# A change to a kernel

A Trainium2 kernel in raw Bass. Each change is traced through the code before it is run; then its result is given, and at the end why.

## The inputs

From the reference program:

~~~python
D_MODEL = 1024
BATCH = 1
SEQ = 256
DEPTH = 2
N_META = 16
DEEPNORM_ALPHA = (2 * DEPTH) ** 0.25
DEEPNORM_BETA = (8 * DEPTH) ** -0.25
LN_EPS = 1e-5
RG_WIDTH = 1344
RG_BLOCKS = 8
RG_BLOCK_W = RG_WIDTH // RG_BLOCKS
RG_CONV_W = 4
RG_C = 8.0
GLA_HEADS = 4
GLA_DK = D_MODEL // 2 // GLA_HEADS
GLA_DV = D_MODEL // GLA_HEADS
GLA_QK = GLA_HEADS * GLA_DK
GLA_VD = GLA_HEADS * GLA_DV
GLA_RANK = 16
GLA_TAU = 16.0
GLA_CHUNK = 64
GLA_PAD = (-N_META) % GLA_CHUNK
D_FF = 3584
N_EXPERTS = 8
TOP_K = 2
N_REC = (DEPTH + 1) // 2
N_GLA = DEPTH // 2
DEPTH_2 = 1
CHUNK = 64
Q_BLOCK = 128
EPS = 1e-6
MLA_HEADS = 8
MLA_NOPE = 64
MLA_ROPE = 32
MLA_QK = MLA_NOPE + MLA_ROPE
MLA_V = 64
MLA_Q_LORA = 384
MLA_KV_LORA = 256
ROPE_THETA = 10000.0
DIFF_HEADS = 4
DIFF_HEAD_DIM = 64
DIFF_V = 2 * DIFF_HEAD_DIM
REL_BUCKETS = 32
REL_MAX_DIST = 128
MIX_WIDTH = MLA_HEADS * MLA_V + DIFF_HEADS * DIFF_V
IN_WIDTH = sum(IN_WIDTHS)
IN_SPLITS = np.cumsum(IN_WIDTHS)[:-1].tolist()
N_GROUPS = 4
def setup_inputs(seed=0):
    out = dict(first_inputs(seed))
    for name, value in second_inputs(seed + 1).items():
        if name != "x":
            out[name + "_2"] = value
    return out
def setup_inputs(seed=0):
    import zlib
    import numpy as np
    out = dict(_drawn_inputs(seed))
    spreads = {}
    factors = {'rg_b_gates': 8.0,
     'gla_b_gate': 3.771,
     'gla_norm_g': 8.0,
     'b_ada_2': 2.726,
     'norm1_g_2': 6.603,
     'mla_cq_g_2': 8.0,
     'mla_ckv_g_2': 8.0,
     'mla_q_g_2': 8.0,
     'mla_k_g_2': 8.0,
     'diff_q_g_2': 8.0,
     'diff_k_g_2': 8.0,
     'lambda_q1_2': 8.0,
     'lambda_k1_2': 7.549,
     'lambda_q2_2': 8.0,
     'lambda_k2_2': 5.703,
     'diff_subln_g_2': 4.345,
     'norm2_g_2': 2.77,
     'b_rg_2': 7.099,
     'b_re_2': 8.0}
    for name, (base, spread) in spreads.items():
        noise = np.random.default_rng([zlib.crc32(name.encode()), seed]).standard_normal(out[name].shape)
        drawn = base * np.exp(spread * noise) if base else spread * noise
        out[name] = __import__('jax').numpy.asarray(drawn.astype(out[name].dtype))
    for name, factor in factors.items():
        out[name] = (out[name] * factor).astype(out[name].dtype)
    return out
~~~

## The kernel

This version passes the check below. Parts that the changes do not touch are left out, as marked.

~~~python
from contextlib import ExitStack
import math
import numpy as np
import concourse.bass as bass
from concourse import mybir
F32 = mybir.dt.float32
F32R = mybir.dt.float32r
I32 = mybir.dt.int32
U32 = mybir.dt.uint32
ALU = mybir.AluOpType
ACT = mybir.ActivationFunctionType
AX = mybir.AxisListType
# ... lines 13 to 15 left out
T = 272
CW = 2048
NRAW, NSPL = 4, 3
NRING, CAP = 13, 64
# ... lines 20 to 25 stand in the diff
         (8, 24), (12, 25), (16, 26), (23, 27), (32, 28), (46, 29), (64, 30), (91, 31)]
TILES = [(2, 16, 0), (0, 128, 16), (1, 128, 144)]
# ... lines 28 to 48 left out
    def up(self, *keys, by=1):
        self.n += by
        for key in keys:
            self.value[key] = self.n
        return by
    def label(self, key):
        self.value[key] = self.n
    def at(self, *key):
        return 1 if Sig.counting else self.value[key]
# ... lines 58 to 71 left out
        assert not Sig.counting or key not in self.of, key
# ... lines 73 to 87 left out
class Stream:
    def __init__(self, raw, hi, lo, pe, name=""):
        self.raw, self.hi, self.lo, self.pe, self.name = raw, hi, lo, pe, name
        self.chunks, self.split, self.index, self.stop, self.kept = [], [], {}, None, set()
    def add(self, key, rows, n, pieces, split=True, zero=False, keep=False):
        i = len(self.chunks)
        if keep:
            self.kept.add(i)
        if split:
            self.split.append(i)
        self.index[key] = i
        self.chunks.append((key, rows, n, pieces, len(self.split) - 1 if split else None, zero))
# ... lines 100 to 102 left out
def build(nc, d, out):
# ... lines 104 to 108 left out
    landed = {n: Sig(sem(f"s_{n}_in")) for n in (
        "ident", "x", "vec", "row", "cst", "ln0", "ln1", "ln2", "ln3", "rw1", "rw2", "wgu", "bgr", "ngb", "pos0", "pos1",
        "posr", "relb", "small", "br", "out")}
    M = Stream([Sig(sem(f"s_raw{i}_in")) for i in range(NRAW)], Sig(sem("s_hi")), Sig(sem("s_lo")), pe)
    cst = sb("cst", [128, C_END])
    with ExitStack() as own:
# ... lines 115 to 117 left out
        raw = right("raw", [128, NRAW, CW])
        whi = right("whi", [128, NSPL, CW], F32R)
        wlo = right("wlo", [128, NSPL, CW], F32R)
# ... lines 121 to 125 left out
    ring = right("ring", [128, NRAW + 2 * NSPL, CW])
# ... lines 127 to 146 left out
    def by_rows(w, o, m, n):
        return lambda s: [(s.rearrange("p (k n) -> p k n", k=m), w[:, o:o + n].rearrange("(k p) n -> p k n", p=128))]
    def by_blocks(w, j, p):
        return lambda s: [(s.rearrange("p (i n) -> p i n", i=2), w[2 * p * j:2 * p * j + 2 * p, :].rearrange("(i p) n -> p i n", p=p))]
    w_rg, w_ro, w_gl, w_i2 = d["rg_w_in"][0], d["rg_w_out"][0], d["gla_w_in"][0], d["w_in_2"][0]
    wgt, w_ada = d["rg_w_gates"][0], d["w_ada_2"][0]
    n_ada = iter(range(24))
    def plan_ada(n):
        for _ in range(n):
            j = next(n_ada)
            M.add(("ada", j), 128, CW, by_rows(w_ada, 256 * j, 8, 256), split=False)
# ... lines 158 to 163 left out
        return pieces
# ... lines 165 to 196 stand in the diff
# ... lines 197 to 199 left out
    def plan_first(S, key):
        w_in, w_out = d["moe_w_in"][0], d["moe_w_out"][0]
        def chunk(x, u, nm, gi, j):
# ... lines 203 to 210 left out
            S.add((key, x, nm, gi, j, u), 128, CW, pieces, split=False)
# ... lines 212 to 219 left out
    for j in range(5):
        M.add(("wi", j), 128, CW, by_rows(w_i2, 256 * j, 8, 256))
    for j in range(2):
        M.add(("uq", j), 128, 3 * 384, by_rows(d["w_uq_2"][0], 384 * j, 3, 384))
    M.add(("ukv", 0), 128, 2 * 1024, by_rows(d["w_ukv_2"][0], 0, 2, 1024))
    for j in range(5, 8):
        M.add(("wi", j), 128, CW, by_rows(w_i2, 256 * j, 8, 256))
    M.add(("wi", 8), 128, 8 * 160, by_rows(w_i2, 2048, 8, 160))
    for j in range(4):
        M.add(("wo", j), 128, CW, by_blocks(d["w_o_2"][0], j, 128))
    def plan_pairs(S, key):
        rows_of = lambda w, j, m: (lambda s: [(s.rearrange("p (k n) -> p k n", k=m), w.rearrange("(p k) n -> p k n", p=128)[:, j * m:j * m + m, :])])
        for what, x in moe_order(8, 512):
            for nm, n in (("g", "w_gate_2"), ("u", "w_up_2")) if what == "u" else (("d", "w_down_2"),):
                for j in range(2):
                    for u in range(2):
                        S.add((key, x, nm, j, u), 128, CW, rows_of(d[n][0, 2 * x + u], j, 2 if nm == "d" else 4), split=False)
# ... lines 237 to 260 left out
    at = [0]
# ... lines 262 to 271 left out
    sp = ph("sp", [112, 6, 12])
# ... lines 273 to 276 left out
    R = ph("R", [112, 12, T])
# ... lines 278 to 316 left out
    more1 = ph("more1", [128, NMORE1, CW])
# ... lines 318 to 356 left out
    more = ph("more", [128, 2, CW])
# ... lines 358 to 366 left out
    def weights(e, S, key):
        i = S.index[key]
        _, rows, n, _, s, _ = S.chunks[i]
# ... lines 370 to 374 left out
    def used(S, key):
        return ("used", S.index[key])
    def split_hi(e, S, s):
        if s >= (len(S.split) if S.stop is None else S.stop):
            return
        i = S.split[s]
        _, rows, n, _, _, _ = S.chunks[i]
        e.wait_ge(S.raw[i % NRAW].s, S.raw[i % NRAW].at(i))
        if s >= NSPL:
            e.wait_ge(S.pe.s, S.pe.at("used", S.split[s - NSPL]))
        e.activation(whi[0:rows, s % NSPL, 0:n], raw[0:rows, i % NRAW, 0:n], ACT.Copy).then_inc(S.hi.s, S.hi.up((s,)))
    def split_lo(e, S, s):
        if s >= (len(S.split) if S.stop is None else S.stop):
            return
        i = S.split[s]
        _, rows, n, _, _, _ = S.chunks[i]
        e.wait_ge(S.hi.s, S.hi.at(s))
        e.tensor_tensor(wlo[0:rows, s % NSPL, 0:n], raw[0:rows, i % NRAW, 0:n], whi[0:rows, s % NSPL, 0:n].bitcast(F32),
                        ALU.subtract).then_inc(S.lo.s, S.lo.up((s,)))
# ... lines 394 to 415 left out
    def act_turn(e, key, tiles, nk, hi, gain=None, shift=None, tmp=None):
# ... lines 417 to 436 left out
    def dve_turn(e, key, tiles, nk, hi, lo, gain=None, shift=None, tmp=None):
# ... lines 438 to 459 left out
        for _ in range(3):
# ... lines 461 to 467 left out
        for key in keys:
# ... lines 469 to 473 left out
    def pe_modulation(e, j0, n):
        def columns(j):
            p = bank.take(e, "adac", j)
            e.wait_ge(act.s, act.at("ada_row", j))
            for i in range(2):
                ins = e.matmul(p[:, i:i + 1], ada_row[j % 2][:, 128 * i:128 * i + 128], silo[:, :], start=True, stop=True)
            ins.then_inc(pe.s, pe.up(("adac", j)))
            bank.give(("adac", j), (act, "ada_col", j))
        for j in range(j0, j0 + n):
            w = weights(e, M, ("ada", j)).rearrange("p (k n) -> p k n", k=8)
            p = bank.take(e, "ada", j)
            if j == 0:
                e.wait_ge(act.s, act.at("silc"))
                e.wait_ge(landed["cst"].s, landed["cst"].at("all"))
            for k in range(8):
                a = 32 * (k % 4)
                ins = e.matmul(p[a:a + 32, 0:256], silp[:, k, :], w[:, k, :], start=k < 4, stop=k >= 4)
            ins.then_inc(pe.s, pe.up(("ada", j), used(M, ("ada", j))))
            bank.give(("ada", j), (act, "ada_row", j))
            if j:
                columns(j - 1)
        if j0 + n == 24:
            columns(23)
    def act_modulation(e, j0, n):
        def columns(j):
            e.wait_ge(pe.s, pe.at("adac", j))
            for i in range(2):
                ins = e.activation(modc[:, 2 * j + i:2 * j + i + 1], bank("adac", j)[:, i:i + 1], ACT.Identity,
                                   bias=colA[:, 64 + 2 * j + i:65 + 2 * j + i])
                ins.then_inc(act.s, act.up(("ada_col", j)))
        for j in range(j0, j0 + n):
            e.wait_ge(pe.s, pe.at("ada", j))
            if j >= 2:
                e.wait_ge(pe.s, pe.at("adac", j - 2))
            e.activation(ada_row[j % 2], bank("ada", j)[:, 0:256], ACT.Copy).then_inc(act.s, act.up(("ada_row", j)))
            if j:
                columns(j - 1)
        if j0 + n == 24:
            columns(23)
    def pe_meta_rows(e, p, key, parts):
        i = M.index[key]
        w = raw[0:M.chunks[i][1], i % NRAW, 0:CW].rearrange("p (i n) -> p i n", i=2)
# ... lines 516 to 520 left out
    def dve_ln(e, key, tiles, ready, s, n_split, sums=True):
        e.wait_ge(dve.s, dve.n)
        e.memset(mv[:, :, :], 1.0).then_inc(dve.s, dve.up())
        if sums:
            e.wait_ge(pe.s, pe.at(*ready))
            for t, n, _ in tiles:
                for c in range(4 if t == 2 else 0):
                    a = h[0:n, t, 256 * c:256 * c + 256]
                    e.scalar_tensor_tensor(a, a, ALPHA, bank(key, t)[32 * c:32 * c + n, 0:256], ALU.mult, ALU.add).then_inc(
                        dve.s, dve.up((key, "sum")))
                for q in range(0 if t == 2 else 2):
                    a = h[0:n, t, q * 512:(q + 1) * 512]
                    e.scalar_tensor_tensor(a, a, ALPHA, bank(key, t, q)[0:n, :], ALU.mult, ALU.add).then_inc(dve.s, dve.up((key, "sum")))
        e.wait_ge(dve.s, dve.n)
        for t, n, _ in tiles:
            for q in range(2):
                e.bn_stats(st[0:n, t, q, :], h[0:n, t, q * 512:(q + 1) * 512]).then_inc(dve.s, dve.up())
        e.wait_ge(dve.s, dve.n)
        for t, n, _ in tiles:
            e.bn_aggr(mv[0:n, t, :], st[0:n, t, :, :]).then_inc(dve.s, dve.up())
        e.wait_ge(dve.s, dve.n)
        e.tensor_scalar(rs[:, 0, 0:3], mv[:, :, 1], LN_EPS, None, ALU.add).then_inc(dve.s, dve.up())
        dve_rsqrt(e, rs[:, 1, 0:3], rs[:, 0, 0:3], rtmp[:, 0:3])
        e.wait_ge(dve.s, dve.n)
        e.scalar_tensor_tensor(rs[:, 0, 0:3], mv[:, :, 0], -1.0, rs[:, 1, 0:3], ALU.mult, ALU.mult).then_inc(dve.s, dve.up((key, "stat")))
        for _ in range(n_split):
            split_lo(e, M, s)
            s += 1
        for t, n, _ in tiles:
            a = h[0:n, t, :]
            if t != 0:
                e.tensor_scalar(a, a, mv[0:n, t, 0:1], rs[0:n, 1, t:t + 1], ALU.subtract, ALU.mult).then_inc(dve.s, dve.up((key, "norm")))
        return s
# ... lines 554 to 564 left out
        for t, n, _ in tiles:
# ... lines 566 to 568 left out
        for t, n, _ in tiles:
# ... lines 570 to 576 left out
    rowA, rowB = lnt[:, 1344:1472], lnt[0:18, 1472:1600]
# ... lines 578 to 584 stand in the diff
        for t in range(2):
            e.dma_start(h[:, t, :], d["x"][0, 128 * t:128 * t + 128]).then_inc(landed["x"].s, landed["x"].up(("all",), by=16))
    def pool_setup(e):
# ... lines 588 to 603 left out
        for j in range(4):
            i = M.index["gt", j]
# ... lines 606 to 611 left out
    def pe_setup(e):
# ... lines 613 to 618 stand in the diff
            ins = e.transpose(p[0:112, 8 * c:8 * c + 8], vec[:, 112 * c:112 * c + 112], cst[0:8, C_ID:C_ID + 8])
# ... lines 620 to 626 left out
    def act_setup(e):
        for s in range(NSPL):
            split_hi(e, M, s)
        act_turn(e, "x0", TILES, 8, xh)
        e.wait_ge(dve.s, dve.at("vT"))
        e.activation(sp[:, 0, :], lam, ACT.Abs).then_inc(act.s, act.up())
        e.wait_ge(act.s, act.n)
        e.activation(sp[:, 0, :], sp[:, 0, :], ACT.Exp, scale=-1.0).then_inc(act.s, act.up(("elam",)))
        e.wait_ge(dve.s, dve.at("col"))
        e.activation(silp[:, :, 0:1], silc.unsqueeze(2), ACT.Silu).then_inc(act.s, act.up(("silc",)))
    def dve_setup(e):
        e.memset(rowB, 0.0).then_inc(dve.s, dve.up(("rowB",)))
        e.memset(silp[:, :, :], 0.0).then_inc(dve.s, dve.up())
        for s in range(NSPL):
            split_lo(e, M, s)
        dve_turn(e, "x0", TILES, 8, xh, xl)
# ... lines 643 to 648 left out
        e.tensor_scalar(sp[:, 1, :], sp[:, 0, :], 2.0, None, ALU.add).then_inc(dve.s, dve.up())
        e.wait_ge(dve.s, dve.n)
        e.reciprocal(sp[:, 1, :], sp[:, 1, :]).then_inc(dve.s, dve.up())
        e.wait_ge(dve.s, dve.n)
        e.tensor_tensor(sp[:, 1, :], sp[:, 1, :], sp[:, 0, :], ALU.mult).then_inc(dve.s, dve.up())
        e.wait_ge(dve.s, dve.n)
        e.tensor_tensor(sp[:, 2, :], sp[:, 1, :], sp[:, 1, :], ALU.mult).then_inc(dve.s, dve.up())
        e.memset(sp[:, 3, :], 1.0 / 17.0).then_inc(dve.s, dve.up())
        for m in (15, 13, 11, 9, 7, 5, 3, 1):
            e.wait_ge(dve.s, dve.n)
            e.tensor_tensor(sp[:, 3, :], sp[:, 3, :], sp[:, 2, :], ALU.mult).then_inc(dve.s, dve.up())
            e.wait_ge(dve.s, dve.n)
            e.tensor_scalar(sp[:, 3, :], sp[:, 3, :], 1.0 / m, None, ALU.add).then_inc(dve.s, dve.up())
        e.wait_ge(dve.s, dve.n)
        e.tensor_tensor(sp[:, 3, :], sp[:, 3, :], sp[:, 1, :], ALU.mult).then_inc(dve.s, dve.up())
        e.tensor_scalar(sp[:, 4, :], lam, -1.0, 0.0, ALU.mult, ALU.max).then_inc(dve.s, dve.up())
        e.wait_ge(dve.s, dve.n)
        e.scalar_tensor_tensor(sp[:, 5, :], sp[:, 3, :], 2.0, sp[:, 4, :], ALU.mult, ALU.add).then_inc(dve.s, dve.up())
        e.wait_ge(dve.s, dve.n)
        e.tensor_scalar(sp[:, 1, :], sp[:, 5, :], -8.0, None, ALU.mult).then_inc(dve.s, dve.up())
        e.tensor_scalar(sp[:, 5, :], sp[:, 5, :], 4.0, None, ALU.mult).then_inc(dve.s, dve.up(("sp",)))
        e.memset(X1[:, :, 0:3], 0.0).then_inc(dve.s, dve.up(("X1",)))
    def pe_rg_in(e, key, back):
        for j in range(6):
            wh, wl = (w.rearrange("p (k n) -> p k n", k=8) for w in weights(e, M, (key, j)))
            for i in range(2):
                m = 2 * j + i
                p = bank.take(e, key, m)[0:112, 0:T]
                for k in range(8):
                    if key == "xr" and m == 0:
                        e.wait_ge(dve.s, dve.at("x0", "lo", k))
                    ins = mm3(e, p, wh[:, k, 112 * i:112 * i + 112], wl[:, k, 112 * i:112 * i + 112], xh[:, k, :], xl[:, k, :],
# ... lines 681 to 692 stand in the diff
                for g in range(2):
                    p = bank.take(e, "gt", 3 * j + mt, g)[0:112, 0:T]
                    kts = ([0, 1], [0, 1, 2], [1, 2])[mt]
                    for kt in kts:
                        ins = mm3(e, p, wh[:, g, kt, 112 * mt:112 * mt + 112], wl[:, g, kt, 112 * mt:112 * mt + 112],
# ... lines 698 to 704 stand in the diff
        for j in range(6):
            wh, wl = (w.rearrange("p (i n) -> p i n", i=2) for w in weights(e, M, ("ro", j)))
            for i in range(2):
                m = 2 * j + i
                e.wait_ge(dve.s, dve.at("y", m))
                for t, n, cc in XTILES:
                    for q in range(2):
                        mm3(e, acc[t, q][0:n, :], xch[:, m, cc:cc + n], xcl[:, m, cc:cc + n],
# ... lines 713 to 722 stand in the diff
        pe.label(("end_rg",))
    def act_rg(e):
        s = NSPL
        def behind(m):
# ... lines 727 to 733 stand in the diff
            e.wait_ge(pe.s, pe.at("xr", m))
# ... lines 735 to 737 left out
            e.activation(X2[:, m, :], p, ACT.Identity, bias=vT[:, m, 4:5], scale=vT[:, m, 3:4]).then_inc(act.s, act.up(("conv", m)))
# ... lines 739 to 780 stand in the diff
            e.wait_ge(dve.s, dve.at("scan", m))
            e.activation(R[:, m, :], bank("gb", m)[0:112, 0:T], ACT.Gelu_apprx_tanh).then_inc(act.s, act.up(("gelu", m)))
# ... lines 783 to 795 stand in the diff
        return s
    def dve_rg(e):
        s = NSPL
        def behind(m):
# ... lines 800 to 806 stand in the diff
            for q in range(3):
# ... lines 808 to 810 left out
                                       ALU.mult, ALU.add).then_inc(dve.s, dve.up(("conv", m)))
# ... lines 812 to 819 stand in the diff
            e.wait_ge(dve.s, dve.n)
            for m in range(3 * j, 3 * j + 3):
# ... lines 822 to 846 stand in the diff
            e.wait_ge(dve.s, dve.n)
            e.tensor_tensor(I[:, m, :], R[:, m, :], X2[:, m, :], ALU.mult).then_inc(dve.s, dve.up(("ym", m)))
# ... lines 849 to 858 stand in the diff
    def pool_ffn_before(e):
        pool_ln(e, 0, (pe, "end_rg"), (act, "end_rg"), (dve, "end_rg"))
    def pe_ffn(e):
        e.wait_ge(landed["cst"].s, landed["cst"].at("all"))
        for j in range(14):
            for nm in "gu":
                wh, wl = (w.rearrange("p (k n) -> p k n", k=8) for w in weights(e, M, ("ffn", nm, j)))
                for i in range(2):
                    p = bank.take(e, "f" + nm, 2 * j + i)[:, 0:T]
                    for k in range(8):
                        if j == 0 and nm == "g" and i == 0:
                            e.wait_ge(dve.s, dve.at("x1", "lo", k))
                        ins = mm3(e, p, wh[:, k, 128 * i:128 * i + 128], wl[:, k, 128 * i:128 * i + 128], xh[:, k, :], xl[:, k, :],
# ... lines 872 to 877 stand in the diff
# ... lines 878 to 887 left out
# ... lines 888 to 894 stand in the diff
        pe.label(("end_ffn",))
    def act_ffn(e, s):
        e.wait_ge(pe.s, pe.at("end_rg"))
        e.wait_ge(dve.s, dve.at("end_rg"))
        for j in range(14):
            for _ in range(2):
                split_hi(e, M, s)
                s += 1
            for f in (2 * j, 2 * j + 1):
# ... lines 904 to 907 left out
# ... lines 908 to 917 stand in the diff
        act_turn(e, "x2", TILES, 8, xh, ln_gain(8), ln_shift(8), ln_tmp)
        act.label(("end_ffn",))
        return s
    def dve_ffn(e, s):
        e.wait_ge(pe.s, pe.at("end_rg"))
        e.wait_ge(act.s, act.at("end_rg"))
        for j in range(14):
            for _ in range(2):
                split_lo(e, M, s)
# ... lines 927 to 935 left out
            if j == 0:
                dve_ln_finish(e, "ln0", 0, TILES)
                dve.label(("ln0", "full"))
        for j in range(12):
            split_lo(e, M, s)
            s += 1
        s = dve_ln(e, "ln1", TILES, ("fd",), s, 1)
        dve_turn(e, "x2", TILES, 8, xh, xl, ln_gain(8), ln_shift(8), ln_tmp)
# ... lines 944 to 968 left out
    def pe_chan(e, key, j, first=None):
# ... lines 970 to 977 left out
    def pe_tokm(e, key, j, tiles, n, tx=None):
# ... lines 979 to 987 left out
    def pe_rows_out(e, key, acc, tiles, tx, between=(None,) * 4):
# ... lines 989 to 1002 left out
    def pe_gla(e):
        wh, wl = (w.rearrange("p (k n) -> p k n", k=8) for w in weights(e, M, ("gz", 0)))
        p = bank.take(e, "gz")[0:16, 0:T]
        for k in range(8):
            e.wait_ge(dve.s, dve.at("x2", "lo", k))
# ... lines 1008 to 1014 stand in the diff
# ... lines 1015 to 1021 left out
        for j in range(2):
# ... lines 1023 to 1029 stand in the diff
            for hh in range(4):
# ... lines 1031 to 1040 left out
        for j in range(4):
            pe_tokm(e, "gv", j, TILES, 256)
# ... lines 1043 to 1056 left out
        for t, n, cc in XTILES:
            for pr in range(2):
                p = bank.take(e, "o", t, pr)
                for hh in (2 * pr, 2 * pr + 1):
                    o = slice(256 * (hh % 2), 256 * (hh % 2) + 256)
                    e.matmul(p[:, o], sc[:, t, 128 * hh:128 * hh + 128], vt[:, t, 256 * hh:256 * hh + 256], start=True, stop=False)
                    for u in range(2):
                        ins = e.matmul(p[64 * u:64 * u + 64, o], E3[:, hh, cc + 64 * u:cc + 64 * u + 64],
# ... lines 1065 to 1071 stand in the diff
        pe_rows_out(e, "go", acc, XTILES, "x3")
        for t, q in acc:
            bank.give(("ln2", t, q), (dve, "ln2", "sum"))
        pe_modulation(e, 21, 3)
# ... lines 1076 to 1078 left out
        pe.label(("end_gla",))
# ... lines 1080 to 1086 stand in the diff
        e.wait_ge(dve.s, dve.at("E1"))
# ... lines 1088 to 1095 left out
        e.activation(fl(E4), fl(lg), ACT.Exp, scale=1.0 / 16).then_inc(act.s, act.up(("E4",)))
# ... lines 1097 to 1103 stand in the diff
        for key, tiles, dst, f in (("gv", TILES, vt, ACT.Copy), ("gr", XTILES, rt, ACT.Silu)):
            for j in range(4):
                for t, n, _ in tiles:
                    if t == tiles[-1][0] and (key, j) not in (("gr", 2), ("gr", 3)):
                        split_hi(e, M, s)
                        s += 1
# ... lines 1110 to 1116 stand in the diff
        act_turn(e, "x3", XTILES, 8, xh)
        for j in range(2):
            split_hi(e, M, s)
            s += 1
        act_modulation(e, 21, 3)
        for _ in range(2):
            split_hi(e, M, s)
# ... lines 1124 to 1128 left out
    def dve_gla(e, s):
# ... lines 1130 to 1133 left out
        for _ in range(2):
            split_lo(e, M, s)
# ... lines 1136 to 1163 left out
        for j in range(2):
            split_lo(e, M, s)
            s += 1
            for m in (2 * j, 2 * j + 1):
                p = bank("gk", m)[:, 0:T]
                e.wait_ge(pe.s, pe.at("gk", m))
                e.tensor_tensor(E2[:, m, :], p, E2[:, m, :], ALU.mult).then_inc(dve.s, dve.up())
                e.wait_ge(act.s, act.at("E4"))
                e.tensor_tensor(E4[:, m, :], p, E4[:, m, :], ALU.mult).then_inc(dve.s, dve.up(("gk", m)))
        e.wait_ge(dve.s, dve.at("decs"))
        for j in range(2):
            split_lo(e, M, s)
# ... lines 1176 to 1187 left out
        for j in range(6):
            split_lo(e, M, s)
# ... lines 1190 to 1224 left out
        for _ in range(2):
            split_lo(e, M, s)
            s += 1
        dve_turn(e, "x3", XTILES, 8, xh, xl)
        for j in range(2):
            split_lo(e, M, s)
            s += 1
        s = dve_ln(e, "ln2", XTILES, ("go",), s, 2)
# ... lines 1233 to 1239 left out
        up = cst[:, C_UP:C_UP + 128]
# ... lines 1241 to 1256 left out
    hi_at = lambda key: ring[:, NSPL + M.chunks[M.index[key]][4] % NSPL, :]
    lo_at = lambda key: ring[:, M.chunks[M.index[key]][4] % NSPL, :]
    def ring_slots(nm, last, more, end):
        split = [i for i in range(last - NRAW, last) if M.chunks[i][4] is not None]
        out = [(ring[:, 2 * NSPL + i % NRAW, :], ((M.lo, M.chunks[i][4]),)) for i in split]
        out += [(f((nm, i)), ((pe, "used", M.index[nm, i]),)) for i in (1, 2, 3) for f in (hi_at, lo_at)]
# ... lines 1263 to 1265 left out
    def load_ring(e, C, slots, main):
        for i, (_, _, _, pieces, _, _) in enumerate(C.S.chunks):
# ... lines 1268 to 1270 left out
            elif main:
# ... lines 1272 to 1275 left out
    def load_first(e, C, main):
        place = {}
        for i, ((key, x, _, _, _, u), _, _, pieces, _, _) in enumerate(C.S.chunks):
# ... lines 1279 to 1281 left out
            elif main:
# ... lines 1283 to 1291 left out
    def pair_weights(e, C, slots, key, m):
        both = []
        for u in range(2):
            i = C.S.index[(*key, u)]
# ... lines 1296 to 1299 left out
    def pair_used(C, key):
        return [("ring", C.S.name, C.S.index[(*key, u)]) for u in range(2)]
    def dve_places(e):
        p, io = bank("rank", 8), cst[:, C_IO:C_IO + 8]
        key, rank, back, number, many = (srt[:, i, :] for i in range(5))
# ... lines 1305 to 1342 left out
    def pe_first(e, C, key, w, extra=None):
# ... lines 1344 to 1392 left out
        def scatter(x):
            e.wait_ge(C.dve.s, C.dve.at(key, "yl", x, 1))
            e.wait_ge(C.dve.s, C.dve.at(key, "yol", x))
            for t in range(2):
# ... lines 1397 to 1400 left out
                for i, n in enumerate(("yoh", "yol")):
                    for q in range(2):
                        r = slice(64 * q, 64 * q + 64)
# ... lines 1404 to 1478 left out
    def act_first(e, C, key, w, extra=None):
# ... lines 1480 to 1506 left out
        def up(x):
            step = 0
            for gi, (o, n) in enumerate(GROUPS):
                for nm in "gu":
                    for j in range(n // 256):
                        step += 1
                        if x + 1 < NP1 and step == 10:
                            choose_sel(x + 1)
                        if x + 1 < NP1 and 11 <= step < 15:
                            part(x + 1, step - 11)
                        if gi and nm == "g" and j == 0:
                            turn(x, gi - 1)
                        if extra is not None:
                            extra(e, x, step)
                    if nm == "g":
                        e.wait_ge(C.pe.s, C.pe.at(key, "g", x, gi))
                        for b in range(n // 512):
                            if gi or x:
                                y_, g_ = (x, gi - 1) if gi else (x - 1, 3)
                                e.wait_ge(C.pe.s, C.pe.at(key, "turno", y_, g_))
                            e.activation(w["sgm"][:, b, :], bk(key, "g", x, gi, b)[:, :], ACT.Silu).then_inc(
                                C.act.s, C.act.up((key, "silu", x, gi, b)))
                        e.activation(w["sgo"][:, 0:n // 4], bk(key, "go", x, gi)[:, 0:n // 4], ACT.Silu).then_inc(
                            C.act.s, C.act.up((key, "siluo", x, gi)))
# ... lines 1531 to 1547 left out
    def dve_first(e, C, key, w, r, extra=None):
        bk = C.bank
        def choose(x):
# ... lines 1551 to 1554 left out
            for t in range(2):
                for a, n, o, u in ((0, 64, CAP_A * r, 0), (64, 64, CAP_B * r, 1), *((128 + 32 * c, 32, CAP_A * r + 64, 0) for c in range(4))):
                    io = cst[:, C_IO + o:C_IO + o + n] if o + n <= 256 else far[:, o - 256:o - 256 + n]
                    s = slice(2 * x + u, 2 * x + u + 1)
# ... lines 1559 to 1570 left out
        def up(x):
            step = 0
            for gi, (o, n) in enumerate(GROUPS):
                for nm in "gu":
                    for j in range(n // 256):
                        step += 1
                        if step == 2 and x:
                            gather_out(x - 1)
                        if extra is not None:
                            extra(e, x, step)
                e.wait_ge(C.pe.s, C.pe.at(key, "u", x, gi))
                for b in range(n // 512):
                    g = w["sgm"][:, b, :]
                    e.wait_ge(C.act.s, C.act.at(key, "silu", x, gi, b))
                    e.tensor_tensor(g, g, bk(key, "u", x, gi, b)[:, :], ALU.mult).then_inc(C.dve.s, C.dve.up((key, "mul", x, gi, b)))
                g = w["sgo"][:, 0:n // 4]
                e.wait_ge(C.act.s, C.act.at(key, "siluo", x, gi))
                e.tensor_tensor(g, g, bk(key, "uo", x, gi)[:, 0:n // 4], ALU.mult).then_inc(C.dve.s, C.dve.up((key, "mulo", x, gi)))
            choose(x + 2)
# ... lines 1590 to 1635 left out
        for t, _, cc in QTILES:
# ... lines 1637 to 1734 left out
        for i, (_, bk) in enumerate(STEPS):
# ... lines 1736 to 1753 left out
    def pe_pairs(e, C, key, w, extra=None):
# ... lines 1755 to 1792 left out
        def up(x, before):
            e.wait_ge(C.act.s, C.act.at(key, "part", x, 1))
            u = 128 * (x % 2)
            step = 0
            for nm in "gu":
                p = bk.take(e, key, nm, x)
                for kh in range(2):
                    both = pair_weights(e, C, SLOTS, (key, x, nm, kh), 4)
                    for k in range(4):
                        kk_ = 4 * kh + k
                        for v in range(2):
                            ins = e.matmul(p[64 * v:64 * v + 64, :], xg[:, kk_, u + 64 * v:u + 64 * v + 64], both[v][:, k, :],
                                           start=kk_ == 0, stop=kk_ == 7)
                    ins.then_inc(C.pe.s, C.pe.up(*pair_used(C, (key, x, nm, kh)), (key, nm, x)))
                    step += 1
                    if step == 1 and x + 1 < NP:
                        choose_sel(x + 1)
                    if step == 2 and before >= 0:
                        scatter(before)
                    if step in (2, 3) and x + 1 < NP:
                        part(x + 1, step - 2)
                    if extra is not None:
                        extra(e, x, step)
                bk.give((key, nm, x), (C.act, key, "silu", x) if nm == "g" else (C.dve, key, "mul", x))
# ... lines 1817 to 1847 left out
    def act_pairs(e, C, key, w, extra=None):
# ... lines 1849 to 1871 left out
        def up(x):
            for step in range(1, 5):
                if step == 1 and x + 1 < NP:
                    choose_sel(x + 1)
                if step == 2:
                    e.wait_ge(C.pe.s, C.pe.at(key, "g", x))
                    if x >= 2:
                        e.wait_ge(C.pe.s, C.pe.at(key, "turn", x - 2))
                    e.activation(w["sg"][:, x % 2, :], bk(key, "g", x)[:, :], ACT.Silu).then_inc(C.act.s, C.act.up((key, "silu", x)))
                if step in (2, 3) and x + 1 < NP:
                    part(x + 1, step - 2)
                if extra is not None:
                    extra(e, x, step)
# ... lines 1885 to 1903 left out
    def dve_pairs(e, C, key, w, r, extra=None):
# ... lines 1905 to 1915 left out
        def up(x):
            for step in range(1, 5):
                if step == 4:
                    g = w["sg"][:, x % 2, :]
                    e.wait_ge(C.act.s, C.act.at(key, "silu", x))
                    e.wait_ge(C.pe.s, C.pe.at(key, "u", x))
                    e.tensor_tensor(g, g, bk(key, "u", x)[:, :], ALU.mult).then_inc(C.dve.s, C.dve.up((key, "mul", x)))
                if extra is not None:
                    extra(e, x, step)
            choose(x + 2)
# ... lines 1926 to 2002 left out
    def act_mean_sq(e, key):
# ... lines 2004 to 2008 left out
        e.wait_ge(dve.s, dve.at(key, "root"))
# ... lines 2010 to 2016 left out
    def act_tokm(e, key, j, tiles, s, dst, f=ACT.Copy):
        for t, n, _ in tiles:
# ... lines 2019 to 2209 left out
        for t, _, cc in QTILES:
# ... lines 2211 to 2409 left out
    def dve_mid(e):
# ... lines 2411 to 2505 left out
        for t in range(2):
            for q in range(2):
                a = slice(512 * q, 512 * q + 512)
                e.tensor_tensor(pj[:, t, a], bank("wo", t, q)[:, :], g1t[:, a], ALU.mult).then_inc(dve.s, dve.up(("gated", t, q)))
# ... lines 2510 to 2616 left out
        M.stop = first_split
# ... lines 2618 to 2625 left out
        M.stop = len(M.split)
# ... lines 2627 to 2632 left out
        M.stop = first_split
# ... lines 2634 to 2641 left out
        M.stop = len(M.split)
# ... lines 2643 to 2713 left out
~~~

## The check

Each version is built for the chip and then run in the instruction-level simulator with its race detector on. The run must end, and the outputs must be finite and agree with the reference within bounds. A version can fail by a data race, a semaphore race, a deadlock, NaN or inf, wrong values, a read of memory that it has not written, or a refusal by the build. The simulator fills memory that was never written with NaN and refuses most reads of bytes that still belong to an earlier tile.

## Change 1, to the kernel above

~~~diff
--- before.py
+++ after.py
@@ -20,6 +20,7 @@
 NRING1, NMORE1, CAP_A, CAP_B = 11, 1, 96, 64
 NP1 = 4
 GROUPS = [(0, 1024), (1024, 1024), (2048, 1024), (3072, 512)]
+FFN_ADA = (3, 6, 9)
 LAMBDA_INIT = 0.8 - 0.6 * math.exp(-0.3 * 0)
 STEPS = [(-90, 14), (-63, 13), (-45, 12), (-31, 11), (-22, 10), (-15, 9), (-11, 8), (-7, 7), (-6, 6), (-5, 5),
          (-4, 4), (-3, 3), (-2, 2), (-1, 1), (0, 0), (1, 17), (2, 18), (3, 19), (4, 20), (5, 21), (6, 22), (7, 23),
@@ -165,32 +166,36 @@
     for j in range(6):
         M.add(("xr", j), 128, 8 * 224, by_rows(w_rg, 1344 + 224 * j, 8, 224))
     for j in range(4):
-        plan_ada(2 if j == 0 else 1)
         M.add(("gt", j), 112, 2 * 3 * 336, gate_pieces(j), zero=True)
-    plan_ada(3)
     for j in range(6):
         M.add(("gb", j), 128, 8 * 224, by_rows(w_rg, 224 * j, 8, 224))
     for j in range(6):
+        if j == 4:
+            plan_ada(2)
         M.add(("ro", j), 112, CW, by_blocks(w_ro, j, 112), keep=True)
-    plan_ada(3)
     for j in range(14):
         M.add(("ffn", "g", j), 128, CW, by_rows(d["ffn_w_in"][0], 256 * j, 8, 256))
         M.add(("ffn", "u", j), 128, CW, by_rows(d["ffn_w_in"][0], 3584 + 256 * j, 8, 256))
+        if j == 0:
+            plan_ada(2)
+        elif j in FFN_ADA:
+            plan_ada(1)
     for j in range(14):
         M.add(("ffn", "d", j), 128, CW, by_blocks(d["ffn_w_out"][0], j, 128), keep=True)
     plan_ada(3)
     M.add(("gz", 0), 128, 128, by_rows(w_gl, 3072, 8, 16))
-    plan_ada(3)
-    for j in range(2):
-        M.add(("gk", j), 128, CW, by_rows(w_gl, 512 + 256 * j, 8, 256))
+    plan_ada(1)
+    M.add(("gk", 0), 128, CW, by_rows(w_gl, 512, 8, 256))
+    plan_ada(5)
+    M.add(("gk", 1), 128, CW, by_rows(w_gl, 768, 8, 256))
     for j in range(2):
         M.add(("gq", j), 128, CW, by_rows(w_gl, 256 * j, 8, 256))
     plan_ada(1)
     for nm, o in (("gv", 1024), ("gr", 2048)):
         for j in range(4):
             M.add((nm, j), 128, CW, by_rows(w_gl, o + 256 * j, 8, 256))
-    plan_ada(3)
     for j in range(4):
+        plan_ada((3, 1, 0, 0)[j])
         M.add(("go", j), 128, CW, by_blocks(d["gla_w_out"][0], j, 128))
     plan_ada(3)
     def moe_order(ne, F):
@@ -578,7 +583,6 @@
     flat8 = lambda a: a.rearrange("a (k p) -> (a k) p", p=128)
     Qt = X1[:, :, 0:T]
     lam = vT[:, :, 7]
-    n_mod1, n_late = [2, 1, 1, 1], [2, 1, 0, 1]
     def sp_setup(e):
         e.dma_start(cst[:, 0:C_CM], d["consts"][:, 0:C_CM]).then_inc(landed["ident"].s, landed["ident"].up(("all",), by=16))
         e.dma_start(h[0:16, 2, :], d["meta_tokens"]).then_inc(landed["x"].s, landed["x"].up(by=16))
@@ -613,6 +617,7 @@
         e.wait_ge(landed["ident"].s, landed["ident"].at("all"))
         e.wait_ge(landed["x"].s, landed["x"].at("all"))
         pe_turn(e, "x0", src_h, TILES, 8)
+    def pe_vectors(e):
         e.wait_ge(landed["vec"].s, landed["vec"].at("all"))
         p = bank.take(e, "vec")
         for c in range(12):
@@ -681,12 +686,11 @@
                               k == 0, k == 7)
                 ins.then_inc(pe.s, pe.up((key, m), used(M, (key, j))) if i else pe.up((key, m)))
                 bank.give((key, m), (act, back, m))
+            if key == "xr" and j == 0:
+                pe_vectors(e)
     def pe_rg(e):
         pe_rg_in(e, "xr", "conv")
-        j0 = 0
         for j in range(4):
-            pe_modulation(e, j0, n_mod1[j])
-            j0 += n_mod1[j]
             wh, wl = (w.rearrange("p (g k n) -> p g k n", g=2, k=3) for w in weights(e, M, ("gt", j)))
             e.wait_ge(dve.s, dve.at("xc", 3 * j + 2))
             for mt in range(3):
@@ -698,7 +702,6 @@
                                   xch[:, 3 * j + kt, :], xcl[:, 3 * j + kt, :], kt == kts[0], kt == kts[-1])
                     ins.then_inc(pe.s, pe.up(("gt", 3 * j + mt, g), used(M, ("gt", j))))
                     bank.give(("gt", 3 * j + mt, g), (act, "gate", 3 * j + mt, g))
-        pe_modulation(e, 5, 3)
         pe_rg_in(e, "gb", "gelu")
         acc = {(t, q): bank.take(e, "ln0", t, q) for t, _, _ in XTILES for q in range(2)}
         front = bank.take(e, "ln0", 2)
@@ -713,10 +716,12 @@
                                   wh[:, i, 512 * q:512 * q + 512], wl[:, i, 512 * q:512 * q + 512], m == 0, m == 11)
             ins = pe_meta_rows(e, front, ("ro", j), [(I[:, m, 0:32], m == 0, m == 11) for m in (2 * j, 2 * j + 1)])
             ins.then_inc(pe.s, pe.up(("ro",), used(M, ("ro", j))))
+            if j == 3:
+                pe_modulation(e, 0, 2)
         for t, q in acc:
             bank.give(("ln0", t, q), (dve, "ln0", "sum"))
         bank.give(("ln0", 2), (dve, "ln0", "sum"))
-        pe_modulation(e, 8, 3)
+        pe_modulation(e, 2, 2)
         e.wait_ge(act.s, act.at("ln0", "norm"))
         e.wait_ge(dve.s, dve.at("ln0", "norm"))
         pe_turn(e, "x1", src_h, TILES, 8)
@@ -727,7 +732,7 @@
             e.wait_ge(dve.s, dve.at("conv", m))
             e.activation(xch[:, m, :], X2[:, m, :], ACT.Copy).then_inc(act.s, act.up(("xc", m)))
         for m in range(12):
-            if m in (1, 3, 5, 7):
+            if m in (1, 3, 5, 7, 10):
                 split_hi(e, M, s)
                 s += 1
             p = bank("xr", m)[0:112, 0:T]
@@ -739,42 +744,38 @@
             if m:
                 behind(m - 1)
         behind(11)
-        j0 = 0
-        def root(j):
-            z = slice(3 * j, 3 * j + 3)
-            e.wait_ge(dve.s, dve.at("gated", j))
-            e.activation(R[:, z, :], R[:, z, :], ACT.Sqrt).then_inc(act.s, act.up(("root", j)))
+        split_hi(e, M, s)
+        s += 1
         for j in range(4):
-            act_modulation(e, j0, n_mod1[j])
-            j0 += n_mod1[j]
-            for _ in range(n_late[j]):
-                split_hi(e, M, s)
-                s += 1
             for m in range(3 * j, 3 * j + 3):
                 for g in range(2):
                     e.wait_ge(pe.s, pe.at("gt", m, g))
                     e.activation((R, I)[g][:, m, :], bank("gt", m, g)[0:112, 0:T], ACT.Sigmoid,
                                  bias=vT[:, m, 5 + g:6 + g]).then_inc(act.s, act.up(("gate", m, g)))
-            e.wait_ge(act.s, act.n)
-            if j == 0:
-                e.wait_ge(dve.s, dve.at("sp"))
+            split_hi(e, M, s)
+            s += 1
+        e.wait_ge(dve.s, dve.at("sp"))
+        for j in range(4):
+            e.wait_ge(act.s, act.at("gate", 3 * j + 2, 1))
             for m in range(3 * j, 3 * j + 3):
                 e.activation(Qt[:, m, :], R[:, m, :], ACT.Exp, scale=sp[:, 1, m:m + 1]).then_inc(act.s, act.up())
             e.wait_ge(act.s, act.n)
             for m in range(3 * j, 3 * j + 3):
                 e.activation(R[:, m, :], R[:, m, :], ACT.Tanh, scale=sp[:, 5, m:m + 1]).then_inc(act.s, act.up(("tanh", j)))
-            if j:
-                root(j - 1)
-        root(3)
-        act_modulation(e, 5, 3)
-        for _ in range(2):
-            split_hi(e, M, s)
-            s += 1
+            if j % 2:
+                split_hi(e, M, s)
+                s += 1
+        for j in range(4):
+            z = slice(3 * j, 3 * j + 3)
+            e.wait_ge(dve.s, dve.at("gated", j))
+            e.activation(R[:, z, :], R[:, z, :], ACT.Sqrt).then_inc(act.s, act.up(("root", j)))
+        split_hi(e, M, s)
+        s += 1
         def behind_y(m):
             e.wait_ge(dve.s, dve.at("ym", m))
             e.activation(xch[:, m, :], I[:, m, :], ACT.Copy).then_inc(act.s, act.up(("yh", m)))
         for m in range(12):
-            if m % 2:
+            if m in (7, 9, 11):
                 split_hi(e, M, s)
                 s += 1
             e.wait_ge(pe.s, pe.at("gb", m))
@@ -783,13 +784,16 @@
             if m:
                 behind_y(m - 1)
         behind_y(11)
-        for j in range(4):
+        for j in range(3):
             split_hi(e, M, s)
             s += 1
-        act_modulation(e, 8, 3)
+        act_modulation(e, 0, 2)
         for _ in range(2):
             split_hi(e, M, s)
             s += 1
+        act_modulation(e, 2, 2)
+        split_hi(e, M, s)
+        s += 1
         act_ln(e, "ln0")
         act_turn(e, "x1", TILES, 8, xh, ln_gain(0), ln_shift(0), ln_tmp)
         act.label(("end_rg",))
@@ -800,7 +804,7 @@
             e.wait_ge(act.s, act.at("xc", m))
             e.tensor_tensor(xcl[:, m, :], X2[:, m, :], xch[:, m, :].bitcast(F32), ALU.subtract).then_inc(dve.s, dve.up(("xc", m)))
         for m in range(12):
-            if m in (1, 3, 5, 7):
+            if m in (1, 3, 5, 7, 10):
                 split_lo(e, M, s)
                 s += 1
             e.wait_ge(act.s, act.at("conv", m))
@@ -812,8 +816,10 @@
             if m:
                 behind(m - 1)
         behind(11)
+        for _ in range(5):
+            split_lo(e, M, s)
+            s += 1
         def scan(j):
-            e.wait_ge(dve.s, dve.n)
             e.wait_ge(act.s, act.at("root", j))
             for m in range(3 * j, 3 * j + 3):
                 e.tensor_tensor(I[:, m, :], R[:, m, :], I[:, m, :], ALU.mult).then_inc(dve.s, dve.up())
@@ -822,25 +828,24 @@
                 e.tensor_tensor_scan(X2[:, m, :], Qt[:, m, :], I[:, m, :], 0.0, ALU.mult, ALU.add).then_inc(dve.s, dve.up(("scan", m)))
         for j in range(4):
             z = slice(3 * j, 3 * j + 3)
-            for _ in range(n_late[j]):
-                split_lo(e, M, s)
-                s += 1
             e.wait_ge(act.s, act.at("tanh", j))
             e.wait_ge(dve.s, dve.n)
             e.tensor_tensor(I[:, z, :], I[:, z, :], X2[:, z, :], ALU.mult).then_inc(dve.s, dve.up())
             e.wait_ge(dve.s, dve.n)
             e.scalar_tensor_tensor(I[:, z, :], Qt[:, z, :], 1.0, I[:, z, :], ALU.add, ALU.mult).then_inc(dve.s, dve.up(("gated", j)))
-            if j:
-                scan(j - 1)
-        scan(3)
-        for _ in range(2):
-            split_lo(e, M, s)
-            s += 1
+            if j % 2:
+                split_lo(e, M, s)
+                s += 1
+        for j in range(4):
+            scan(j)
+            if j == 1:
+                split_lo(e, M, s)
+                s += 1
         def behind_y(m):
             e.wait_ge(act.s, act.at("yh", m))
             e.tensor_tensor(xcl[:, m, :], I[:, m, :], xch[:, m, :].bitcast(F32), ALU.subtract).then_inc(dve.s, dve.up(("y", m)))
         for m in range(12):
-            if m % 2:
+            if m in (7, 9, 11):
                 split_lo(e, M, s)
                 s += 1
             e.wait_ge(act.s, act.at("gelu", m))
@@ -849,10 +854,10 @@
             if m:
                 behind_y(m - 1)
         behind_y(11)
-        for j in range(4):
+        for j in range(5):
             split_lo(e, M, s)
             s += 1
-        s = dve_ln(e, "ln0", TILES, ("ro",), s, 2)
+        s = dve_ln(e, "ln0", TILES, ("ro",), s, 1)
         dve_turn(e, "x1", TILES, 8, xh, xl, ln_gain(0), ln_shift(0), ln_tmp)
         dve.label(("end_rg",))
         return s
@@ -872,6 +877,8 @@
                                   k == 0, k == 7)
                     ins.then_inc(pe.s, pe.up(("f" + nm, 2 * j + i), used(M, ("ffn", nm, j))) if i else pe.up(("f" + nm, 2 * j)))
                     bank.give(("f" + nm, 2 * j + i), (act, "fg", 2 * j + i) if nm == "g" else (dve, "fu", 2 * j + i))
+            if j in FFN_ADA:
+                pe_modulation(e, 4 + FFN_ADA.index(j), 1)
         acc = {(t, q): bank.take(e, "ln1", t, q) for t, _, _ in XTILES for q in range(2)}
         front = bank.take(e, "ln1", 2)
         e.wait_ge(dve.s, dve.at("fa", 27))
@@ -888,7 +895,7 @@
         for t, q in acc:
             bank.give(("ln1", t, q), (dve, "ln1", "sum"))
         bank.give(("ln1", 2), (dve, "ln1", "sum"))
-        pe_modulation(e, 11, 3)
+        pe_modulation(e, 7, 5)
         e.wait_ge(act.s, act.at("ln1", "norm"))
         e.wait_ge(dve.s, dve.at("ln1", "norm"))
         pe_turn(e, "x2", src_h, TILES, 8)
@@ -908,10 +915,12 @@
                 e.activation(g, bank("fg", f)[:, 0:T], ACT.Silu).then_inc(act.s, act.up(("fg", f)))
                 e.wait_ge(dve.s, dve.at("fu", f))
                 e.activation(fah[:, f, :], g, ACT.Copy).then_inc(act.s, act.up(("fa", f)))
+            if j in FFN_ADA:
+                act_modulation(e, 4 + FFN_ADA.index(j), 1)
         for j in range(12):
             split_hi(e, M, s)
             s += 1
-        act_modulation(e, 11, 3)
+        act_modulation(e, 7, 5)
         split_hi(e, M, s)
         s += 1
         act_ln(e, "ln1")
@@ -1008,7 +1017,7 @@
             ins = mm3(e, p, wh[:, k, :], wl[:, k, :], xh[:, k, :], xl[:, k, :], k == 0, k == 7)
         ins.then_inc(pe.s, pe.up(("gz",), used(M, ("gz", 0))))
         bank.give(("gz",), (act, "zT"))
-        pe_modulation(e, 14, 3)
+        pe_modulation(e, 12, 4)
         p = bank.take(e, "bg")
         e.wait_ge(landed["bgr"].s, landed["bgr"].at("all"))
         e.transpose(p[:, 0:4], bgr[:, :], cst[0:4, C_ID:C_ID + 4]).then_inc(pe.s, pe.up(("bg",)))
@@ -1023,7 +1032,7 @@
             pe_chan(e, "gk", j)
         for j in range(2):
             pe_chan(e, "gq", j)
-        pe_modulation(e, 17, 1)
+        pe_modulation(e, 16, 1)
         e.wait_ge(dve.s, dve.at("gk", 3))
         for t, n, cc in TILES:
             p = bank.take(e, "ko", t)
@@ -1065,7 +1074,7 @@
                                        Sst[:, 2 * t + u, 256 * hh:256 * hh + 256], start=False, stop=True)
                     ins.then_inc(pe.s, pe.up(("o", t, hh)))
                 bank.give(("o", t, pr), (dve, "on", t, pr))
-        pe_modulation(e, 18, 3)
+        pe_modulation(e, 17, 4)
         e.wait_ge(dve.s, dve.at("og"))
         pe_turn(e, "x3", lambda t, k: on[:, t, 128 * k:128 * k + 128], XTILES, 8)
         acc = {(t, q): bank.take(e, "ln2", t, q) for t, _, _ in XTILES for q in range(2)}
@@ -1080,7 +1089,7 @@
     def act_gla(e, s):
         e.wait_ge(pe.s, pe.at("gz"))
         e.activation(zT[:, :], bank("gz")[0:16, 0:T], ACT.Copy).then_inc(act.s, act.up(("zT",)))
-        act_modulation(e, 14, 3)
+        act_modulation(e, 12, 4)
         for _ in range(2):
             split_hi(e, M, s)
             s += 1
@@ -1097,7 +1106,7 @@
         for j in range(4):
             split_hi(e, M, s)
             s += 1
-        act_modulation(e, 17, 1)
+        act_modulation(e, 16, 1)
         for t, n, cc in TILES:
             e.wait_ge(pe.s, pe.at("ko", t))
             e.activation(kot[0:n, t, :], bank("ko", t)[0:n, :], ACT.Copy).then_inc(act.s, act.up(("ko", t)))
@@ -1110,7 +1119,7 @@
                     e.wait_ge(pe.s, pe.at(key, j, t))
                     e.activation(dst[0:n, t, 256 * j:256 * j + 256], bank(key, j, t)[0:n, 0:256], f).then_inc(act.s, act.up((key, j, t)))
         act_router_split(e, landed["rw1"], 8, "rw1")
-        act_modulation(e, 18, 3)
+        act_modulation(e, 17, 4)
         for _ in range(2):
             split_hi(e, M, s)
             s += 1
~~~

### Trace

1. Hunks in order.
- `FFN_ADA = (3, 6, 9)` is new.
- The plan of stream `M` is reordered: `ada` chunks move, while split chunks keep their relative order.
- `n_mod1`, `n_late` go.
- The vector transposes move from `pe_setup` into `pe_vectors`, called after `xr` j=0.
- `pe_rg` loses modulations before `gt` and `gb`, gains (0,2) after `ro` 3 and (2,2) after `ro` 5.
- `act_rg` and `dve_rg` get new split places and separate loops for gates, exp/tanh, roots and scans. `scan` loses its wait on `dve.n`.
- FFN gets ada 4, 5, 6 singly and 7 to 11 at the end. GLA gets 12-15, 16 and 17-20; 21-23 stay.

2. Does every ada chunk exist exactly once? Planned: 2+2+3+3+1+5+1+3+1+3 = 24, the length of `iter(range(24))`. Run on PE: 0-1, 2-3, 4, 5, 6, 7-11, 12-15, 16, 17-20, 21-23. ACT has the same list. `columns(j-1)` runs across calls and 23 closes it.

3. Chunk numbers: xr 0-5, gt 6-9, gb 10-15, ro0-3 16-19, ada0,1 20-21, ro4,5 22-23, g0 24, u0 25, ada2,3 26-27, g1 28. Split numbers: xr 0-5, gt 6-9, gb 10-15, ro 16-21, ffn g/u 22-49, d 50-63, gz 64, gk 65-66, gq 67-68, gv 69-72, gr 73-76, go 77-80.

4. Do the split counters agree? ACT from 3: +5=8, +1=9, +4=13, +2=15, +1=16, +3=19, +3=22, +2=24, +1=25. DVE: +5=8, +5=13, +2=15, +1=16, +3=19, +5=24, +1 in `dve_ln`=25. They match, and 25 is also what the removed lines gave, so the later phases start as before.

5. Early splits against `S.pe.at("used", S.split[s - NSPL])`. At m=10, s=7 needs xr4 used, posted with PE m=9, whose bank needs DVE's `col`, already awaited in `act_setup`. s=8 after `behind(11)` needs xr5. After gates j, s=9+j needs gt j used, which those gates already imply. gt3 needs hi 9 (ACT, after gates 0) and lo 9 (DVE's run of five). No cycle.

6. Exp/tanh loop: s=13 needs gb0 used, s=14 needs gb1. Their weights are splits 10 and 11, done on both engines. PE reaches gb m=3 without any gelu if eight banks are free after the gates. s=15 after the roots needs gb2, m=5. DVE asks lo 15 after `scan(1)`; ACT's hi 15 follows `root(3)`, which needs `gated` 3, issued on DVE before every scan. At m=7 s=16 needs gb3, posted by PE m=7, the eighth gb bank; by then gelu 0 to 6 are issued anyway. s=17 and 18 need gb4, gb5 (banks behind gelu 1 and 3). These close.

7. The data waits that went. ACT's Exp reads `R` behind `act.at("gate", 3 * j + 2, 1)`, the last gate of that j. Tanh overwrites `R` after `e.wait_ge(act.s, act.n)`. Sqrt reads what Tanh wrote: it waits `gated` j, and that DVE op waited `tanh` j, so completion is carried. `Qt` aliases `X1`: all DVE convs that read X1 are awaited in `behind`. The `sp` wait stands before the first use of `sp[:, 1` and `sp[:, 5`.

8. `scan(j)` without `dve.n`: could `I` be read before `gated` is written? Queue order alone would not protect it: the Trainium skill's VectorE page says that the DRAIN after each op does not make a same-engine read-after-write safe. Here `act.at("root", j)` comes from an ACT op that waited `dve.at("gated", j)`. The producer is complete. The wait on `dve.n` before the scan itself remains in the context lines.

9. Output part: s=19 needs ro0 used. s=20 is chunk 22, whose raw slot 2 held ro2, a kept chunk, so the load needs ro2 used. s=21 is chunk 23, behind ro3, whose hi 19 is already issued and whose lo 19 heads DVE's five. ACT then reaches `act_modulation(e, 0, 2)`, while PE after ro3 does ada0, ada1, `columns(0)`. ada0 and ada1 loads need ro0 and ro1 used only. PE waits `ada_row` 0; ACT waits `adac` 0 after row 1. These meet.

10. Banks there: four `acc` plus `front` are held, leaving three. ada0, ada1 and adac0 take exactly three, each given to ACT events that do not depend on the accumulators closing. The take policy is in omitted lines; on the printed takes and gives eight banks suffice. The matmuls' `start` clears only their own bank, so the open groups survive.

11. s=22 (g0, chunk 24) follows ada0; s=23 needs ro4 used. ada2,3 follow ro4 and ro5 as raw occupants. s=24 (g1, chunk 28) needs g0's lo, s=22, inside DVE's five, and ro5 used. `dve_ln` asks lo 24 after the sums, so a bank for adac2 that waits on `ln0 sum` is freed first.

12. FFN middle: ada4 is chunk 34; u5 is 38 on that slot and is split 33, asked at j=4, after the modulation behind j=3. ada5 is 41, u8 is 45, split 39, asked at j=7. ada6 is 48, u11 is 52, split 45, at j=10. Each comes one trip after its modulation. For g2 (30) the earlier occupant is ada2, used before FFN.

13. Tail with d13 = D: ada7-9 at D+1..3, gz D+4, ada10 D+5, gk0 D+6, ada11-15 D+7..11, gk1 D+12. PE's 7-11 needs at most ada7, 8, 9 used for later loads. ada12 needs gz's lo (64), ada14 needs gk0's lo (65, in `dve_ln`). gk1 needs ada12 used, s=66, asked after `act_modulation(e, 12, 4)`. gv3 follows ada16; s=72 comes after that. go0 follows gr3; ada20 follows ada17; go1, go2 follow ada18, ada19; go3 follows go0's lo. The final four chunks are still go3, ada21-23, so `ring_slots` sees the same slots.

14. `pe_vectors` late: xr m=0 and 1 need only weights and `x0` lo, both issued before DVE's `vT` work. ACT's first conv is after `act_setup`. PE holds two xr banks, then takes `vec`; no shortage. `ada_row` already had to live across phases because of the deferred column, so using it inside FFN meets no new lifetime. Reuse of `ada_row[j % 2]` waits `adac` j-2.

15. `pool_setup` zeroes gt slots through `M.index["gt", j]`; its waits and the loader's are left out. The old predecessors were mixed (xr4, ada0, gt0, gt1), now xr2-5; nothing printed ties it to fixed slots.

16. Weighing: no fault found in the printed lines. The riskiest access is the `I` read in `scan(j)`, closed by `e.wait_ge(act.s, act.at("root", j))` with root's wait on `gated`. Residual risk lies in the omitted bank, loader and pool lines. The forecast is a pass.

Verdict before the run: it passes the check (chance of passing: 84 in 100).

### Result

The version passed the check. It also gave the right result on a Trainium2 chip.

## Why change 1 passed

A near version deadlocked:

~~~text
DeadlockException: Deadlock detected!
simulate(): machine quiescent with 46 timeline(s) still parked — deadlock:
  core 0 I-13577: parked on SemWait { wait: SyncWait { sync_type: semaphore, id: 101, ant_name: Some("s_act_done"), wait_mode: sem_ge_imm, wait_value: Some(280), wait_reg: None }, receive_overhead_ns: 29 }
  core 0 I-265: parked on SemWait { wait: SyncWait { sync_type: semaphore, id: 100, ant_name: Some("s_pe_done"), wait_mode: sem_ge_imm, wait_value: Some(239), wait_reg: None }, receive_overhead_ns: 0 }
[cut]
~~~

From that version to this one:

~~~diff
--- before.py
+++ after.py
@@ -195,6 +195,6 @@
         for j in range(4):
             M.add((nm, j), 128, CW, by_rows(w_gl, o + 256 * j, 8, 256))
-    plan_ada(4)
     for j in range(4):
+        plan_ada((3, 1, 0, 0)[j])
         M.add(("go", j), 128, CW, by_blocks(d["gla_w_out"][0], j, 128))
     plan_ada(3)
~~~

The easiest place to break was go0's raw slot. Six `split_hi` calls run inside ACT's gv/gr loop, covering splits 72 to 77. Split 77 is go0, issued just before gr1's last tile is evacuated and well before `act_modulation(e, 17, 4)`.

With G as gr3's chunk number, this version gives ada17-19 = G+1..G+3 and go0 = G+4. Since `NRAW` is 4, go0 takes gr3's slot, which is free once gr3 (split 76) is split. The line `plan_ada((3, 1, 0, 0)[j])` keeps this right.

With `plan_ada(4)` go0 becomes G+5 and takes ada17's slot. ada17 is used only in `pe_modulation(e, 17, 4)`, after all gr tiles and the `o` matmuls. ACT stops at split 77. PE never reaches ada17, most likely because it runs out of banks that only ACT's gr evacuations free; the bank policy and PE's gr calls are in left-out lines.

The message fits: one instruction is parked on `s_act_done` (280) and another on `s_pe_done` (239). It names neither engine nor key, so that pair is likely PE's bank wait and a wait for ada17's use. The rule is from the code: a chunk split before a modulation must not sit four chunks behind an ada used in it if PE reaches that ada only after ACT work that stands behind the split. The loader's own wait is in left-out lines.

The trace in hindsight. The forecast was right. Step 13 decided it: "go0 follows gr3" is the fact that separates this version from the near one, and "ada20 follows ada17" is correct too. It did not say that hi 77 is issued inside the gr loop, before `act_modulation(e, 17, 4)`, so the reason this slot matters stayed unstated. The bank policy in step 10, the loader's waits throughout the slot steps and `pool_setup` in step 15 rested on left-out lines. The pass settles those doubts for this schedule, and the chip run gave the right result.

To carry over. When unsplit chunks are moved in a shared load stream, number the chunks and, for each split issued ahead of a modulation, check that the chunk `NRAW` places earlier is not one that only this later modulation uses.
